# A change to a kernel

A Trainium2 kernel in raw Bass. Each change is traced through the code before it is run; then its result is given, and at the end why.

## The inputs

From the reference program:

~~~python
D_MODEL = 1024
BATCH = 1
SEQ = 128
DEPTH = 2
DEC_BATCH = 1
DEC_SEQ = 512
PAST_LEN = 256
GRID_W = 64
MLA_HEADS = D_MODEL // 128
MLA_NOPE = 64
MLA_ROPE = 32
MLA_V = 64
MLA_Q_RANK = 384
MLA_KV_RANK = 256
ROPE_BASE = 10000.0
Q_BLOCK = 128
HG_HEADS = D_MODEL // 256
HG_DK = 64
HG_DV = 64
HG_CHUNK = 16
HG_Z_CLIP = 60.0
MASK_NEG = -1e30
RW_HEADS = D_MODEL // 256
RW_HD = 64
RW_W_RANK = 64
RW_A_RANK = 64
RW_G_RANK = 128
RW_GN_EPS = 64e-5
N_EXPERTS = 16
EXPERT_FF = 1024
EC_FACTOR = 2
MLA_WIDTH = MLA_HEADS * MLA_V
HG_KW = HG_HEADS * HG_DK
HG_WIDTH = HG_HEADS * HG_DV
RW_WIDTH = RW_HEADS * RW_HD
MIX_WIDTH = MLA_WIDTH + HG_WIDTH + RW_WIDTH
MLA_COLS = MLA_Q_RANK + MLA_KV_RANK + MLA_ROPE
HG_COLS = 3 * HG_KW + 2 * HG_WIDTH
RW_COLS = 3 * RW_WIDTH + 2 * RW_W_RANK + 2 * RW_A_RANK + RW_G_RANK
IN_COLS = MLA_COLS + HG_COLS + RW_COLS
DEEPNORM_ALPHA = (2 * DEPTH) ** 0.25
DEEPNORM_BETA = (8 * DEPTH) ** -0.25
LN_EPS = 1e-5
RMS_EPS = 1e-6
~~~

The reference program's inputs, by name, type and shape:

~~~text
x_prompt: float32 [1, 128, 1024]
x_sample: float32 [1, 512, 1024]
cache_ckv: float32 [1, 2, 256, 256]
cache_krope: float32 [1, 2, 256, 32]
state_hgrn: float32 [1, 2, 2, 4, 64, 64]
state_rwkv: float32 [1, 2, 2, 4, 64, 64]
c: float32 [1, 1024]
c_ctx: float32 [1024]
ada_w: float32 [2, 1024, 6144]
ada_b: float32 [2, 6144]
w_in: float32 [2, 1024, 3104]
mla_q_norm: float32 [2, 384]
mla_w_uq: float32 [2, 384, 768]
mla_kv_norm: float32 [2, 256]
mla_w_ukv: float32 [2, 256, 1024]
hg_lb_logits: float32 [2, 2, 256]
hg_norm: float32 [2, 256]
rw_mu: float32 [2, 2, 1152]
rw_w0: float32 [2, 2, 256]
rw_w2: float32 [2, 2, 64, 256]
rw_a0: float32 [2, 2, 256]
rw_a2: float32 [2, 2, 64, 256]
rw_g2: float32 [2, 128, 256]
rw_k_k: float32 [2, 256]
rw_k_a: float32 [2, 256]
rw_r_k: float32 [2, 256]
rw_gn_w: float32 [2, 256]
rw_gn_b: float32 [2, 256]
w_out: float32 [2, 1024, 1024]
ln_g: float32 [2, 2, 1024]
ln_b: float32 [2, 2, 1024]
router: float32 [2, 1024, 16]
ex_w1: float32 [2, 16, 1024, 1024]
ex_w3: float32 [2, 16, 1024, 1024]
ex_w2: float32 [2, 16, 1024, 1024]
~~~

## The kernel

This version passes the check below. Parts that the changes do not touch are left out, as marked.

~~~python
from contextlib import ExitStack
import numpy as np
import concourse.bass as bass
from concourse import mybir
F32 = mybir.dt.float32
U32 = mybir.dt.uint32
ALU = mybir.AluOpType
ACT = mybir.ActivationFunctionType
AX = mybir.AxisListType.X
P = 128
DEPTH, DM, NPR, NSM = 2, 1024, 128, 512
NTOK = NPR + NSM
TILES = NTOK // P
KD = DM // P
PAST = 256
GRID_W = 64
NH, NOPE, ROPE, DV = 8, 64, 32, 64
QK = NOPE + ROPE
QR, KVR = 384, 256
MLA_COLS = QR + KVR + ROPE
HH, HD = 4, 64
HG0 = MLA_COLS
RW0 = HG0 + 5 * HH * HD
NRW = 9
# ... lines 25 to 27 left out
WIDE = 96
ORDER = (((0, CAPS, 0, 1), (CAPS, CAP, CAPS, 0)), ((0, CAPS, WIDE - CAPS, 1), (CAPS, CAP, 0, 0)))
C = 64
NCH = NTOK // C
ARENA = 40600
LV = 7
# ... lines 34 to 40 stand in the diff
    return n + 1 + (n >= NPR)
def constants():
# ... lines 43 to 46 left out
    for j in range(LV):
        h = 1 << j
        same = s // (2 * h) == t // (2 * h)
# ... lines 50 to 55 stand in the diff
        strict, incl = ((a < b), (a <= b)) if d == 0 else ((a > b), (a >= b))
        for r in range(2):
            rwm[r * C:(r + 1) * C, d, :C] = strict
            rwm[r * C:(r + 1) * C, d, C:] = incl
    bds = m[:, 1:7].sum(1).transpose(2, 0, 1)
    blk = (s // C == t // C).astype(np.float32)
# ... lines 62 to 77 left out
    reset[:, 0, 0::C] = 0
    reset[:, 1, C - 1::C] = 0
# ... lines 80 to 92 stand in the diff
def layout(i):
    f = lambda n: np.asarray(i[n])
# ... lines 95 to 102 stand in the diff
        "cvec": np.stack([f("c_ctx").reshape(KD, P), f("c").reshape(KD, P)], -1).transpose(1, 0, 2),
        "ada_w": f("ada_w"), "ada_b": f("ada_b"),
# ... lines 105 to 107 left out
        "w_uv": ukv[..., 1, :].reshape(DEPTH, 2, P, NH * DV).transpose(0, 2, 1, 3),
        "c_ckv": f("cache_ckv").reshape(DEPTH, PAST, KVR), "c_kr": f("cache_krope").reshape(DEPTH, PAST, ROPE),
# ... lines 110 to 117 stand in the diff
        "s_rw": f("state_rwkv").reshape(DEPTH, 2, HH, HD, HD).transpose(0, 1, 2, 4, 3).reshape(DEPTH, 2, 2, P, HD),
        "w_out": f("w_out"), "ln_g": f("ln_g"), "ln_b": f("ln_b"),
# ... lines 120 to 128 left out
class Chain:
    def __init__(self, eng, sem, at=0):
        self.eng, self.sem, self.n = eng, sem, at
    def add(self, ins):
        self.n += 1
        ins.then_inc(self.sem, 1)
        return self.n
    def join(self):
        self.eng.wait_ge(self.sem, self.n)
    def link(self, ins):
        self.add(ins)
        self.join()
def program(nc, d, o, taps=(), depth=DEPTH, stop=99):
    ctx = ExitStack()
    used = []
    with ctx:
        def sb(name, shape, dt=F32):
            return ctx.enter_context(nc.sbuf_tensor(name, shape, dt))
# ... lines 147 to 151 left out
        ident = sb("ident_sb", [P, P])
        hgm = sb("hgm_sb", [P, 2, (LV + 1) * P])
        rwm = sb("rwm_sb", [P, 2, P])
        bds = sb("bds_sb", [P, 2, P])
        blk = sb("blk_sb", [P, P])
# ... lines 157 to 160 left out
        lball = sb("lball", [P, DEPTH, 4])
        lb = sb("lb_sb", [P, 4])
# ... lines 163 to 169 stand in the diff
        mod_d = nc.dram_tensor("mod_d", (2, 6, KD, P), F32, kind="Internal").ap()
        h2_d = nc.dram_tensor("h2_d", (NTOK, DM), F32, kind="Internal").ap()
        def part(at, *shape, rows=P, dt=F32):
            n = int(np.prod(shape))
            v = arena[0:rows, at:at + n]
            if dt != F32:
                v = v.bitcast(dt)
            if len(shape) > 1:
                names = "abcdef"[:len(shape)]
                v = v.rearrange(f"p ({' '.join(names)}) -> p {' '.join(names)}", **dict(zip(names, shape)))
            return v, at + n
        hT, a0 = part(0, KD, NTOK)
# ... lines 182 to 188 stand in the diff
            c = Chain(eng, chains[kind], count[kind])
            return c
        def done(kind, c):
            count[kind] = c.n
        S = {n: sem(n) for n in ("ld_const", "tap", "st_y")}
        S.update({n: ctx.enter_context(nc.semaphore(n)) for n in ("ld_x0", "ld_x1") + EXPERT_WEIGHT_SEMS})
        with nc.Block() as block:
# ... lines 196 to 199 left out
            def _(sp):
                for dst, src in ((ident, "ident"), (blk, "blk"), (rot, "rot")):
                    sp.dma_start(dst[:, :], d[src]).then_inc(S["ld_const"], 16)
                sp.dma_start(hgm[:, :, :].rearrange("p a b -> p (a b)"), d["hgm"]).then_inc(S["ld_const"], 16)
                sp.dma_start(rwm[:, :, :].rearrange("p a b -> p (a b)"), d["rwm"]).then_inc(S["ld_const"], 16)
                sp.dma_start(bds[:, :, :].rearrange("p a b -> p (a b)"), d["bds"]).then_inc(S["ld_const"], 16)
# ... lines 206 to 208 left out
                sp.dma_start(lg.rearrange("p a b -> p (a b)"), d["lb"]).then_inc(S["ld_const"], 16)
# ... lines 210 to 250 left out
        e = Shared()
        e.nc, e.d, e.o, e.x, e.ident, e.hgm = nc, d, o, x, ident, hgm
# ... lines 253 to 259 stand in the diff
        with nc.Fori(0, depth) as l:
            e.l = l
            last = []
# ... lines 263 to 294 left out
def phase_modulation(e):
    nc, d, l, S = e.nc, e.d, e.l, e.S
# ... lines 297 to 302 left out
    ps = e.ps
    with nc.Block() as block:
        @block.sync
        def _(sp):
            e.clear_last(sp)
            sp.dma_start(brow, d["ada_b"][l].rearrange("(o n) -> o n", o=1).to_broadcast([2, 6 * DM])).then_inc(S["ld_adab"], 16)
            for n in range(NB):
                if n >= RING:
                    sp.wait_ge(S["ada_ps"], n - RING + 1)
                sp.dma_start(slot[:, n % RING], d["ada_w"][l].rearrange("(k p) n -> p k n", p=P)[:, :, n * 512:(n + 1) * 512]
# ... lines 313 to 319 stand in the diff
            sp.dma_start(mt, e.mod_d.rearrange("g s k p -> (g s k) p")).then_inc(S["mod_in"], 16)
            sp.wait_ge(S["ld_par"], 32)
        @block.tensor
        def _(pe):
# ... lines 324 to 333 left out
            nc.tensor.transpose(ps[:, 0, 0:96], mt, e.ident[0:96, 0:96]).then_inc(S["modt"], 1)
# ... lines 335 to 352 left out
def phase_project(e):
# ... lines 354 to 360 stand in the diff
    groups += [("T", c, g) for c in range(NT) for g in (1, 0)]
    groups += [("tok", t, s) for t in range(TILES) for s in range(3)]
    with nc.Block() as block:
# ... lines 364 to 373 left out
        def _(pe):
            for n, (kind, a, b) in enumerate(groups):
# ... lines 376 to 380 left out
                if kind == "x":
                    for k in range(4):
                        kk = 4 * b + k
# ... lines 384 to 397 left out
        def place(n):
# ... lines 399 to 405 stand in the diff
            return dst, ps[:, n % 8, 0:c1 - c0]
        @block.scalar
        def _(act):
            for n in range(0, len(groups), 2):
                act.wait_ge(S["pj_ps"], n + 1)
                kind, a, b = groups[n]
                if kind == "x":
                    g = 1 if a else 0
                    for k in range(4):
                        kk = 4 * b + k
                        i = nc.scalar.activation(e.hT[:, kk, a * P:(a + 1) * P], ps[:, n % 8, k * P:(k + 1) * P], ACT.Identity,
                                                 bias=e.modc[:, g, 0, kk:kk + 1], scale=e.modc[:, g, 1, kk:kk + 1])
                else:
                    dst, src = place(n)
# ... lines 420 to 445 left out
def phase_attention(e):
    nc, d, o, l, S, ps, tok = e.nc, e.d, e.o, e.l, e.S, e.ps, e.tok
# ... lines 448 to 466 left out
    units = [(h, t) for h in range(NH) for t in range(TILES)]
    U = len(units)
# ... lines 469 to 472 left out
    with nc.Block() as block:
# ... lines 474 to 543 left out
            def scores(i):
                h, t = units[i]
                if t == 0:
                    pe.wait_ge(S["qk_free"], 5 * (h + 1))
                    pe.wait_ge(S["k_rope"], 1)
                if i >= 2:
                    pe.wait_ge(S["sc_exp"], i - 1)
                elif i == 0:
                    pe.wait_ge(S["v_ev"], KT)
                c0, c1 = keys(t)
                m = nc.tensor.matmul(ps[:, 2 * (i % 2), 0:min(512, c1 - c0)], QT[:, h % 2, t * P:(t + 1) * P],
                                     Kh[:, h % 2, c0:min(c0 + 512, c1)], start=True, stop=True)
                if c1 - c0 > 512:
                    m = nc.tensor.matmul(ps[:, 2 * (i % 2) + 1, 0:c1 - c0 - 512], QT[:, h % 2, t * P:(t + 1) * P],
                                         Kh[:, h % 2, c0 + 512:c1], start=True, stop=True)
                m.then_inc(S["sc_ps"], 1)
# ... lines 560 to 654 left out
        def _(dve):
# ... lines 656 to 675 left out
            def rotate(h):
# ... lines 677 to 683 left out
                nc.vector.tensor_tensor(QT[NOPE:QK, b, NPR:NTOK], QT[NOPE:QK, b, NPR:NTOK], r1, ALU.add).then_inc(S["qk_free"], 1)
# ... lines 685 to 700 left out
            for i, (h, t) in enumerate(units):
# ... lines 702 to 711 left out
                src = ps[:, 4:6, :].rearrange("p a b -> p (a b)")
                nc.vector.tensor_copy(pT[:, i % 2, 0:c1 - c0], src[:, 0:c1 - c0]).then_inc(S["pt_sb"], 1)
# ... lines 714 to 781 stand in the diff
                             Sfin[:, dr]).then_inc(S["st_state"], 16)
            sp.wait_ge(S["st_state"], 32)
# ... lines 784 to 823 stand in the diff
                pool.wait_ge(S["lv1"], k)
# ... lines 825 to 994 stand in the diff
    "rw_kmax", "rw_krt", "rw_kn", "rw_kd", "rw_bon", "rw_E", "rw_ex", "rw_pre", "rw_G0", "rw_G", "m_ps", "l_ps",
# ... lines 996 to 999 left out
def phase_rwkv(e):
    nc, d, o, l, S, ps = e.nc, e.d, e.o, e.l, e.S, e.ps
    R = slice(0, NTOK)
    HI, LO = slice(C, P), slice(0, C)
    kk, z = e.part(e.a0, 2, NTOK)
# ... lines 1005 to 1018 left out
    Sfin, z = e.part(z, 4, 2, HD)
    yst0 = z
    Yst, z = e.part(z, 2, TILES, HH, P)
    sq, _ = e.part(yst0, NCH * HH * HD, rows=C)
# ... lines 1023 to 1030 left out
    ys, _ = e.part(e.a2, NCH, HH * HD, rows=C)
    mid, z = e.part(z, 4, NCH)
    end, z = e.part(z, 4, NCH)
# ... lines 1034 to 1037 left out
    rs, z = e.part(z, NCH * HH, rows=C)
# ... lines 1039 to 1057 left out
    with nc.Block() as block:
# ... lines 1059 to 1147 left out
                c.link(nc.gpsimd.tensor_scalar(by_chunk(T[:, 1, R]), KB[:, dp, :, 1, :], -1.0, col("ka", p), ALU.add, ALU.mult))
# ... lines 1149 to 1158 left out
                nc.gpsimd.tensor_scalar(F[:, 6 + p, R], F[:, 6 + p, R], col("rk", p), None, ALU.mult).then_inc(S["rw_bon"], 1)
# ... lines 1160 to 1329 left out
        def _(dve):
# ... lines 1331 to 1338 left out
                    v.add(nc.vector.scalar_tensor_tensor(F[:, c, c0:c1], e.rwT[:, c, q0:q0 + c1 - c0], col("mu0", c), F[:, c, c0:c1],
                                                         ALU.mult, ALU.add))
# ... lines 1341 to 1344 left out
                    v.add(nc.vector.scalar_tensor_tensor(F[:, c, c0:c1], e.rwT[:, c, q0:q0 + c1 - c0], col("mu1", c), F[:, c, c0:c1],
                                                         ALU.mult, ALU.add))
# ... lines 1347 to 1350 left out
                nc.vector.tensor_scalar(kk[:, p, R], F[:, 2 + p, R], col("kk", p), None, ALU.mult).then_inc(S["rw_k0"], 1)
# ... lines 1352 to 1439 left out
            for s, chunks in enumerate(steps):
# ... lines 1441 to 1453 left out
                if s == 1:
                    v.link(nc.vector.tensor_copy(Sm, S0b))
                    dve.sem_inc(S["rw_sfin"], 1)
                dve.sem_inc(S["sm"], 1)
                for dr in range(2):
                    dst = ys[:, chunks[dr], :]
                    src = ps[LO, 5, dr * 4 * HD:(dr + 1) * 4 * HD]
# ... lines 1461 to 1465 left out
                dve.sem_inc(S["y_ev"], 1)
            yv = ys.rearrange("p c (h v) -> p (c h) v", v=HD)
            col3 = lambda a: a.rearrange("p (n o) -> p n o", o=1).to_broadcast([C, NCH * HH, HD])
            row3 = lambda i: e.prow[LO, i:i + 1, :].to_broadcast([C, NCH, HH * HD])
# ... lines 1470 to 1472 left out
            dve.sem_inc(S["gn_c"], 1)
            dve.wait_ge(S["gn_sq"], 1)
            v.link(nc.vector.reduce_sum(rs, sq.rearrange("p (n v) -> p n v", v=HD), AX))
            dve.sem_inc(S["gn_var"], 1)
# ... lines 1477 to 1484 stand in the diff
            v.link(nc.vector.tensor_tensor(Vv, Vv, col3(mu), ALU.mult))
# ... lines 1486 to 1489 left out
            dve.sem_inc(S["rw_out"], 1)
            e.done("dve", v)
def norm_steps(e, pre, src, brow, gb, y, st, src_ready, src_sem):
    nc, S, x = e.nc, e.S, e.x
    def vector(dve, v):
        dve.wait_ge(S[pre + "ld"], 32)
        for t in range(TILES):
# ... lines 1497 to 1505 left out
            if src_sem:
                dve.sem_inc(S[src_sem], 1)
# ... lines 1508 to 1512 left out
            dve.sem_inc(S[pre + "var"], 1)
# ... lines 1514 to 1516 left out
            dve.sem_inc(S[pre + "nm"], 1)
    def scalar(act):
        for t in range(TILES):
            act.wait_ge(S[pre + "var"], t + 1)
            nc.scalar.activation(st[:, t, 14:15], st[:, t, 13:14], ACT.Sqrt, bias=e.eps[:, 1:2]).then_inc(S[pre + "sd"], 1)
# ... lines 1522 to 1544 left out
    nc, d, l, S, ps = e.nc, e.d, e.l, e.S, e.ps
# ... lines 1546 to 1635 left out
    nc, d, l, S, ps = e.nc, e.d, e.l, e.S, e.ps
    mem = expert_memory(e)
    iu, iota, iP, gP, iC, gC = (mem[k] for k in ("iu", "iota", "iP", "gP", "iC", "gC"))
    hT, z = e.part(0, KD, NTOK)
# ... lines 1640 to 1648 left out
    NG = 2 * TILES
# ... lines 1650 to 1746 left out
    nc, d, l, S, ps = e.nc, e.d, e.l, e.S, e.ps
# ... lines 1748 to 1751 left out
    hT = (hA, hB[:, :, P - WIDE:])
# ... lines 1753 to 1880 left out
            def add(i):
                for k, (t, h) in enumerate(blocks):
                    dve.wait_ge(S["sp_ps"], i * 10 + (k + 1))
                    nc.vector.tensor_tensor(yacc[:, t, h * 512:(h + 1) * 512], yacc[:, t, h * 512:(h + 1) * 512], ps[:, 6 + h, :],
                                            ALU.add).then_inc(S["sc_ev"], 1)
# ... lines 1886 to 1909 left out
    nc, S = e.nc, e.S
# ... lines 1911 to 1955 left out
~~~

## The check

Each version is built for the chip and then run in the instruction-level simulator with its race detector on. The run must end, and the outputs must be finite and agree with the reference within bounds. A version can fail by a data race, a semaphore race, a deadlock, NaN or inf, wrong values, a read of memory that it has not written, or a refusal by the build. The simulator fills memory that was never written with NaN and refuses most reads of bytes that still belong to an earlier tile. The race detector takes semaphore waits and drains, with what follows from them, as order. Queue order serves between TensorE's matmuls and transposes, except in the row-tile case below; on another engine it does not order a compute instruction's write after an earlier compute instruction's read, whatever the distance. It also counts as data races, when nothing orders them, two engines on one PSUM bank and 32-partition quadrant, reads included; two matmuls from different row tiles of one tiling mode into one bank and quadrant; and two Pool instructions in which different Q7 cores both read or both write the same 16 partitions, the cores being counted from each operand's start partition. A wait on an engine's compute instruction covers its earlier compute instructions. Most reads of SBUF or PSUM bytes last written under another tensor's name are refused, padding included.

## Change 1, to the kernel above

~~~diff
--- before.py
+++ after.py
@@ -34,7 +34,7 @@
 ALPHA = float((2 * DEPTH) ** 0.25)
 SCALE = float(QK) ** -0.5
 PAD = NTOK + 3
-TOKC = MLA_COLS + 2 * HH * HD
+TOKC = MLA_COLS + HH * HD
 HGT = 6
 WRING = 6
 def pad_at(n):
@@ -50,6 +50,8 @@
         m[0, j + 1] = same & (s % (2 * h) < h) & (t % (2 * h) >= h)
         m[1, j + 1] = m[0, j + 1].T
     hgm = m.transpose(2, 0, 1, 3).reshape(P, 2 * (LV + 1) * P)
+    far = [[i[(i % (2 << j) >= 1 << j) != (d == 1)] for j in range(LV)] for d in range(2)]
+    hgf = np.stack([np.concatenate([m[d, 0]] + [m[d, j + 1][:, far[d][j]] for j in range(LV)], 1) for d in range(2)], 1)
     rwm = np.zeros((P, 2, P), np.float32)
     a, b = np.arange(C)[:, None], np.arange(C)[None, :]
     for d in range(2):
@@ -80,13 +82,14 @@
     iota = np.broadcast_to(np.arange(NTOK, dtype=np.float32), (P, NTOK))
     base = np.broadcast_to(np.where(np.arange(CAP) < CAPS, NPR, 0).astype(np.float32), (NE, CAP))
     return {
-        "ident": np.eye(P, dtype=np.float32), "hgm": hgm, "rwm": rwm.reshape(P, -1), "bds": bds.reshape(P, -1),
+        "ident": np.eye(P, dtype=np.float32), "hgm": hgm, "hgf": hgf, "rwm": rwm.reshape(P, -1), "bds": bds.reshape(P, -1),
         "blk": blk, "rope": rope.reshape(QK, -1), "rot": rot, "reset": reset.reshape(P, -1), "iota": iota,
         "base": base,
     }
 PC = {}
 _n = 0
-for _name, _w in (("qn", 3), ("mu0", 9), ("mu1", 9), ("w0", 4), ("a0", 4), ("kk", 2), ("ka", 2), ("rk", 2)):
+for _name, _w in (("qn", 3), ("mu0", 9), ("mu1", 9), ("w0", 4), ("a0", 4), ("kk", 2), ("ka", 2), ("rk", 2),
+                   ("hn", 2)):
     PC[_name] = _n
     _n += _w
 NPC = _n
@@ -95,8 +98,9 @@
     cols = lambda a: a.reshape(DEPTH, -1, P).transpose(0, 2, 1)
     w = f("w_in").reshape(DEPTH, KD, P, -1)
     tch = [HG0 + P * n for n in (0, 1)] + [HG0 + 2 * HH * HD + P * n for n in range(4)] + [RW0 + P * n for n in range(NRW)]
+    tch += [HG0 + 4 * HH * HD + P * n for n in (0, 1)]
     w_t = np.stack([w[:, :, :, c:c + P] for c in tch], 1).transpose(0, 1, 3, 2, 4)
-    tok = np.concatenate([w[..., :MLA_COLS], w[..., HG0 + 256:HG0 + 512], w[..., HG0 + 1024:HG0 + 1280]], -1)
+    tok = np.concatenate([w[..., :MLA_COLS], w[..., HG0 + 256:HG0 + 512]], -1)
     ukv = f("mla_w_ukv").reshape(DEPTH, 2, P, NH, 2, NOPE)
     out = {
         "x": np.concatenate([f("x_prompt").reshape(NPR, DM), f("x_sample").reshape(NSM, DM)], 0),
@@ -110,8 +114,8 @@
         "lb": f("hg_lb_logits").reshape(DEPTH * 4, P).T,
         "pcol": np.concatenate([cols(f(n)) for n in
                                 ("mla_q_norm",)] + [cols(f("rw_mu")[:, 0]), cols(f("rw_mu")[:, 1])] +
-                               [cols(f(n)) for n in ("rw_w0", "rw_a0", "rw_k_k", "rw_k_a", "rw_r_k")], -1),
-        "prow": np.concatenate([f(n) for n in ("mla_kv_norm", "hg_norm", "rw_gn_w", "rw_gn_b")], -1),
+                               [cols(f(n)) for n in ("rw_w0", "rw_a0", "rw_k_k", "rw_k_a", "rw_r_k", "hg_norm")], -1),
+        "prow": np.concatenate([f(n) for n in ("mla_kv_norm", "rw_gn_w", "rw_gn_b")], -1),
         "w_wa": np.stack([f("rw_w2"), f("rw_a2")], 1).reshape(DEPTH, 2, P, HH * HD).transpose(0, 2, 1, 3),
         "w_g2": f("rw_g2"),
         "s_hg": f("state_hgrn").reshape(DEPTH, 2, 2, P, HD),
@@ -163,7 +167,7 @@
         oml = sb("oml", [P, 4])
         modc = sb("modc", [P, 2, 6, KD])
         pcol = sb("pcol_sb", [P, NPC])
-        prow = sb("prow_sb", [P, 4, 256])
+        prow = sb("prow_sb", [P, 3, 256])
         eps = sb("eps_sb", [P, 3])
         arena = sb("arena", [P, ARENA])
         ps = ctx.enter_context(nc.psum_tensor("ps", [P, 8, 512], F32))
@@ -182,7 +186,8 @@
         mixT = hT
         hgT, a1 = part(a0, HGT, NTOK)
         rwT, a2 = part(a1, NRW, PAD)
-        tok, FREE = part(a2, TILES, TOKC)
+        tok, z = part(a2, TILES, TOKC)
+        gT, FREE = part(z, 2, NTOK)
         chains = {k: sem(k + "_chain") for k in ("dve", "act", "pool", "pe")}
         count = dict.fromkeys(chains, 0)
         def chain(kind, eng):
@@ -253,7 +258,7 @@
         e.rwm, e.bds, e.blk, e.rope, e.rot, e.reset = rwm, bds, blk, rope, rot, reset
         e.scT, e.lball, e.lb, e.oml, e.modc, e.pcol = scT, lball, lb, oml, modc, pcol
         e.prow, e.eps, e.ps, e.mod_d, e.h2_d, e.part = prow, eps, ps, mod_d, h2_d, part
-        e.hT, e.mixT, e.hgT, e.rwT, e.tok, e.a0 = hT, mixT, hgT, rwT, tok, a0
+        e.hT, e.mixT, e.hgT, e.rwT, e.tok, e.gT, e.a0 = hT, mixT, hgT, rwT, tok, gT, a0
         e.a1, e.a2, e.FREE, e.chains, e.count, e.chain = a1, a2, FREE, chains, count, chain
         e.done = done
         clear_all()
@@ -313,7 +318,7 @@
                              ).then_inc(S[f"ld_ada{n % RING}"], 16)
             sp.dma_start(e.pcol[:, :], d["pcol"][l]).then_inc(S["ld_par"], 16)
             sp.dma_start(e.prow[:, :, :].rearrange("p a b -> p (a b)"),
-                         d["prow"][l].rearrange("(o n) -> o n", o=1).to_broadcast([P, 1024])).then_inc(S["ld_par"], 16)
+                         d["prow"][l].rearrange("(o n) -> o n", o=1).to_broadcast([P, 3 * 256])).then_inc(S["ld_par"], 16)
             sp.wait_ge(S["ada_row"], NB)
             sp.dma_start(e.mod_d.rearrange("g s k p -> g (s k p)"), mrow).then_inc(S["mod_out"], 16)
             sp.wait_ge(S["mod_out"], 16)
@@ -354,7 +359,7 @@
     nc, d, l, S, ps = e.nc, e.d, e.l, e.S, e.ps
     tokw, z = e.part(e.FREE, KD, TOKC)
     ring, z = e.part(z, WRING, KD, P)
-    NT = HGT + NRW
+    NT = HGT + NRW + 2
     spans = ((0, 512), (512, MLA_COLS), (MLA_COLS, TOKC))
     groups = [("x", t, h) for t in range(TILES) for h in range(2)]
     NX = len(groups)
@@ -399,7 +404,12 @@
             kind, a, b = groups[n]
             if kind == "T":
                 c0, c1 = (NPR, NTOK) if b else (0, NPR)
-                dst = e.hgT[:, a, c0:c1] if a < HGT else e.rwT[:, a - HGT, pad_at(c0):pad_at(c0) + c1 - c0]
+                if a < HGT:
+                    dst = e.hgT[:, a, c0:c1]
+                elif a < HGT + NRW:
+                    dst = e.rwT[:, a - HGT, pad_at(c0):pad_at(c0) + c1 - c0]
+                else:
+                    dst = e.gT[:, a - HGT - NRW, c0:c1]
             else:
                 c0, c1 = spans[b]
                 dst = e.tok[:, a, c0:c1]
@@ -714,68 +724,90 @@
             output(U - 1)
             e.done("dve", v)
 HGRN_SEMS = (
-    "st_state", "ld_hg", "hg_q", "hg_z", "hg_e", "hg_prep", "lv0", "lv1", "at_ps", "at_sb", "oh_ps", "ou_sb",
-    "kr_ps", "kr_sb", "kv_ps", "st_new", "hg_state", "hg_o", "hg_sq", "hg_ss", "hg_rt", "hg_on", "ho_ps", "ho_ev",
+    "st_state", "ld_hg", "hg_mask", "hg_zero", "hg_s0", "hg_q", "hg_z", "hg_e", "hg_prep", "hg_kl0", "lv0", "lv1", "at_ps", "at_sb",
+    "oh_ps", "ou_sb", "kr_ps", "kr_sb", "kv_ps", "st_new", "hg_state", "hg_g", "hg_o", "hg_sq", "hg_ss", "hg_rt", "hg_on",
 )
 def phase_hgrn(e):
     nc, d, o, l, S, ps, tok = e.nc, e.d, e.o, e.l, e.S, e.ps, e.tok
+    HP = P // 2
     q = e.hgT[:, 0:2, :]
     f = e.hgT[:, 2:6, :]
-    vcol, gcol = MLA_COLS, MLA_COLS + HH * HD
+    qz = e.mixT[:, 4:8, :].rearrange("p (a b) n -> p a b n", a=2)
+    oT = tok[:, :, 0:2 * P].rearrange("p t (a n) -> p t a n", a=2)
+    vcol = MLA_COLS
     kT, z = e.part(e.FREE, 4, NTOK)
-    QL, KL, Pb, Rb, KRt, Sst = [], [], [], [], [], []
+    QL, QF, KL, KR, Pb, Rb, KRt, Sst = [], [], [], [], [], [], [], []
     for _ in range(2):
-        v, z = e.part(z, LV + 1, 2, P); QL.append(v)
-        v, z = e.part(z, LV, 2, P); KL.append(v)
+        v, z = e.part(z, LV, 2, 2, HP); QL.append(v)
+        v, z = e.part(z, 2, P); QF.append(v)
+        v, z = e.part(z, LV - 1, 2, P); KL.append(v)
+        v, z = e.part(z, 2, P); KR.append(v)
         v, z = e.part(z, 2, P); Pb.append(v)
         v, z = e.part(z, 2, P); Rb.append(v)
         v, z = e.part(z, 2, P); KRt.append(v)
-        v, z = e.part(z, 2, 2, HD); Sst.append(v)
+        v, z = e.part(z, 2, 2, 2, HD); Sst.append(v)
     Sfin, z = e.part(z, 2, 2, HD)
     Ft, z = e.part(z, 2 * TILES, 2)
-    am, z = e.part(z, 2, (LV + 1) * P)
-    oS, z = e.part(z, TILES, HH * HD)
-    ssq, z = e.part(z, TILES * HH)
+    am, z = e.part(z, 2, 4 * (LV + 2) * HP)
+    hgf, z = e.part(z, 2, (LV + 2) * HP)
     assert z <= ARENA, z
+    sq = kT[:, 0:2, :].rearrange("p a n -> p (a n)").rearrange("p (t a n) -> p t a n", t=TILES, a=2)
+    rs = kT[:, 2:4, :]
+    og = am[:, 0, 0:2 * NTOK].rearrange("p (a n) -> p a n", a=2)
     units = [(0, 0), (0, 1), (1, 0), (4, 1), (2, 0), (3, 1), (3, 0), (2, 1), (4, 0), (1, 1)]
     U = len(units)
     last = ((4, 0), (1, 1))
-    def levels(eng, c, u):
+    NG = 5
+    parts = ((0, P), (P, NTOK))
+    def halves(a, h, s):
+        return a.rearrange("p a (n s h) -> p a n s h", s=2, h=h)[:, :, :, s, :]
+    def levels(eng, c, u, tile_free):
         t, dr = units[u]
         cols = slice(t * P, (t + 1) * P)
-        Pd, Rd = Pb[dr], Rb[dr]
+        Pd, Rd, k = Pb[dr], Rb[dr], kT[:, 2 * dr:2 * dr + 2, cols]
         c.add(eng.tensor_copy(Pd, f[:, 2 * dr:2 * dr + 2, cols]))
         c.link(eng.memset(Rd, 1.0))
+        yield
         near, far = (0, 1) if dr == 0 else (1, 0)
-        yield
-        for j in range(LV + 1):
+        for j in range(LV):
             h = 1 << j
-            i = c.add(eng.tensor_tensor(QL[dr][:, j], q[:, :, cols], Pd, ALU.mult))
-            yield
+            n = P // (2 * h)
+            for a in range(2):
+                c.add(eng.tensor_tensor(
+                    QL[dr][:, j, a].rearrange("p b (n h) -> p b n h", h=h),
+                    qz[:, a, :, cols].rearrange("p b (n s h) -> p b n s h", s=2, h=h)[:, :, :, far, :],
+                    halves(Pd, h, far)[:, a:a + 1].to_broadcast([P, 2, n, h]), ALU.mult))
+                yield
             if j:
-                c.add(eng.tensor_tensor(KL[dr][:, j - 1], kT[:, 2 * dr:2 * dr + 2, cols], Rd, ALU.mult))
+                c.add(eng.tensor_tensor(halves(KL[dr][:, j - 1], h, near), halves(k, h, near), halves(Rd, h, near), ALU.mult))
                 yield
             c.join()
-            if j == LV:
-                end = P - 1 if dr == 0 else 0
-                c.link(eng.tensor_copy(Ft[:, u, :], Pd[:, :, end:end + 1].rearrange("p a b -> p (a b)")))
-                break
-            Pv = Pd.rearrange("p a (n s h) -> p a n s h", s=2, h=h)
-            Rv = Rd.rearrange("p a (n s h) -> p a n s h", s=2, h=h)
-            n = P // (2 * h)
             edge = h - 1 if dr == 0 else 0
-            c.link(eng.tensor_tensor(Rv[:, :, :, near, :], Rv[:, :, :, near, :],
-                                     Pv[:, :, :, far, edge:edge + 1].to_broadcast([P, 2, n, h]), ALU.mult))
+            c.link(eng.tensor_tensor(halves(Rd, h, near), halves(Rd, h, near),
+                                     halves(Pd, h, far)[:, :, :, edge:edge + 1].to_broadcast([P, 2, n, h]), ALU.mult))
             yield
-            c.link(eng.tensor_tensor(Pv[:, :, :, far, :], Pv[:, :, :, far, :],
-                                     Pv[:, :, :, near, edge:edge + 1].to_broadcast([P, 2, n, h]), ALU.mult))
+            c.link(eng.tensor_tensor(halves(Pd, h, far), halves(Pd, h, far),
+                                     halves(Pd, h, near)[:, :, :, edge:edge + 1].to_broadcast([P, 2, n, h]), ALU.mult))
             yield
+        tile_free()
+        end = P - 1 if dr == 0 else 0
+        c.add(eng.tensor_copy(Ft[:, u, :], Pd[:, :, end:end + 1].rearrange("p a b -> p (a b)")))
+        c.add(eng.tensor_tensor(KR[dr], k, Rd, ALU.mult))
+        yield
+        c.link(eng.tensor_tensor(QF[dr], q[:, :, cols], Pd, ALU.mult))
+    def bank(g):
+        w = 512 if g < 4 else 256
+        return ps[:, g, 0:w], slice(512 * g, 512 * g + w)
     with nc.Block() as block:
         @block.sync
         def _(sp):
             e.clear_last(sp)
+            sp.dma_start(hgf, d["hgf"]).then_inc(S["hg_mask"], 16)
+            sp.wait_ge(S["hg_s0"], 1)
             for dr in range(2):
-                sp.dma_start(Sst[dr][:, 1], d["s_hg"][l, dr].rearrange("a p v -> p a v")).then_inc(S["ld_hg"], 16)
+                for b in range(2):
+                    sp.dma_start(Sst[dr][b * HD:(b + 1) * HD, 1, :, b, :],
+                                 d["s_hg"][l, dr, :, b * HD:(b + 1) * HD, :].rearrange("a p v -> p a v")).then_inc(S["ld_hg"], 16)
             sp.wait_ge(S["hg_state"], 2)
             for dr in range(2):
                 sp.dma_start(o["n_hg"][0, l, dr].rearrange("(a b) k v -> a (b k) v", a=2).rearrange("a p v -> p a v"),
@@ -784,40 +816,51 @@
         @block.scalar
         def _(act):
             a = e.chain("act", act)
-            nc.scalar.activation(q, q, ACT.Silu).then_inc(S["hg_q"], 1)
-            a.add(nc.scalar.activation(tok[:, :, gcol:gcol + HH * HD], tok[:, :, gcol:gcol + HH * HD], ACT.Silu))
-            act.wait_ge(S["hg_z"], 1)
-            nc.scalar.activation(kT, f, ACT.Exp, scale=-1.0).then_inc(S["hg_e"], 1)
+            for i, (c0, c1) in enumerate(parts):
+                act.wait_ge(S["hg_z"], i + 1)
+                a.add(nc.scalar.activation(kT[:, :, c0:c1], f[:, :, c0:c1], ACT.Sigmoid, scale=-1.0))
+                a.join()
+                nc.scalar.activation(f[:, :, c0:c1], f[:, :, c0:c1], ACT.Sigmoid).then_inc(S["hg_e"], 1)
+                if i == 0:
+                    act.wait_ge(S["hg_zero"], 1)
+                for b in range(2):
+                    r = slice(b * HD, (b + 1) * HD)
+                    a.add(nc.scalar.activation(qz[r, :, b, c0:c1], q[r, :, c0:c1], ACT.Silu))
+                a.join()
+                nc.scalar.activation(q[:, :, c0:c1], q[:, :, c0:c1], ACT.Silu).then_inc(S["hg_q"], 1)
             for u, (t, dr) in enumerate(units):
                 if (t, dr) in last:
                     continue
                 act.wait_ge(S["kr_ps"], u + 1)
                 if u >= 2:
                     act.wait_ge(S["kv_ps"], u - 1)
-                nc.scalar.activation(KRt[dr], ps[:, 6, 0:2 * P].rearrange("p (a b) -> p a b", a=2), ACT.Copy
+                nc.scalar.activation(KRt[dr], ps[:, 7, 0:2 * P].rearrange("p (a b) -> p a b", a=2), ACT.Copy
                                      ).then_inc(S["kr_sb"], 1)
+            nc.scalar.activation(e.gT, e.gT, ACT.Silu).then_inc(S["hg_g"], 1)
             act.wait_ge(S["hg_o"], 1)
-            nc.scalar.activation(QL[0][:, 0:5].rearrange("p a b c -> p (a b c)"), oS.rearrange("p a b -> p (a b)"),
-                                 ACT.Square).then_inc(S["hg_sq"], 1)
-            act.wait_ge(S["hg_ss"], 1)
-            nc.scalar.activation(ssq, ssq, ACT.Sqrt, bias=e.eps[:, 0:1], scale=1.0 / HD).then_inc(S["hg_rt"], 1)
-            for t in range(TILES):
-                act.wait_ge(S["ho_ps"], t + 1)
-                nc.scalar.activation(e.mixT[:, 4:6, t * P:(t + 1) * P], ps[:, t % 4, 0:2 * P].rearrange("p (k n) -> p k n", k=2),
-                                     ACT.Copy).then_inc(S["ho_ev"], 1)
+            nc.scalar.activation(sq, oT, ACT.Square).then_inc(S["hg_sq"], 1)
+            for p in range(2):
+                act.wait_ge(S["hg_ss"], p + 1)
+                nc.scalar.activation(rs[:, p, :], ps[:, 2 * p:2 * p + 2, :].rearrange("p a b -> p (a b)")[:, 0:NTOK], ACT.Sqrt,
+                                     bias=e.eps[:, 0:1], scale=1.0 / HD).then_inc(S["hg_rt"], 1)
             e.done("act", a)
         @block.gpsimd
         def _(pool):
             c = e.chain("pool", pool)
-            pool.wait_ge(S["hg_prep"], 1)
-            pool.wait_ge(S["hg_q"], 1)
+            nc.gpsimd.memset(qz, 0.0).then_inc(S["hg_zero"], 1)
+            nc.gpsimd.memset(KL[0], 0.0).then_inc(S["hg_kl0"], 1)
+            c.add(nc.gpsimd.memset(KL[1], 0.0))
+            c.join()
             k = 0
             for u, (t, dr) in enumerate(units):
                 if dr == 0:
                     continue
+                if k < 2:
+                    pool.wait_ge(S["hg_prep"], k + 1)
+                    pool.wait_ge(S["hg_q"], k + 1)
                 if k:
-                    pool.wait_ge(S["oh_ps"], HH * (u - 1))
-                for _ in levels(nc.gpsimd, c, u):
+                    pool.wait_ge(S["at_ps"], NG * (u - 1))
+                for _ in levels(nc.gpsimd, c, u, lambda: pool.wait_ge(S["oh_ps"], u - 1) if k else None):
                     pass
                 k += 1
                 nc.gpsimd.memset(Rb[1][:, 0, 0:1], 1.0).then_inc(S["lv1"], 1)
@@ -825,170 +868,175 @@
             e.done("pool", c)
         @block.tensor
         def _(pe):
-            kr = [0]
-            def att(i):
-                u, h = divmod(i, HH)
+            def scores(u):
                 t, dr = units[u]
                 cols = slice(t * P, (t + 1) * P)
-                hp, r = h // 2, slice(HD * (h % 2), HD * (h % 2) + HD)
-                if h == 0:
-                    pe.wait_ge(S[f"lv{dr}"], u // 2 + 1)
-                if i >= 2:
-                    pe.wait_ge(S["at_sb"], i - 1)
-                for j in range(LV + 1):
-                    lhs = kT[r, 2 * dr + hp, cols] if j <= 1 else KL[dr][r, j - 2, hp, :]
-                    rhs = q[r, hp, cols] if j == 0 else QL[dr][r, j - 1, hp, :]
-                    m = nc.tensor.matmul(ps[:, 2 * (i % 2) + j // 4, (j % 4) * P:(j % 4 + 1) * P], lhs, rhs, start=True, stop=True)
-                m.then_inc(S["at_ps"], 1)
-            def out(i):
-                u, h = divmod(i, HH)
+                def level(hp, j, dst):
+                    nc_k = kT[:, 2 * dr + hp, cols] if j == 1 else KL[dr][:, j - 2, hp, :]
+                    return nc.tensor.matmul(dst, nc_k, QL[dr][:, j - 1, hp].rearrange("p b n -> p (b n)"), start=True, stop=True)
+                pe.wait_ge(S[f"lv{dr}"], u // 2 + 1)
+                for g in range(NG):
+                    if u:
+                        pe.wait_ge(S["at_sb"], NG * (u - 1) + g + 1)
+                    if g < 4:
+                        two = ps[:, g, :].rearrange("p (b n) -> p b n", b=2)
+                        if g % 2 == 0:
+                            nc.tensor.matmul(two[:, :, 0:P], kT[:, 2 * dr + g // 2, cols], qz[:, g // 2, :, cols], start=True, stop=True)
+                            where = ((1, P), (2, P + HP))
+                        else:
+                            where = tuple((3 + n, n * HP) for n in range(4))
+                        for j, at in where:
+                            m = level(g // 2, j, two[:, :, at:at + HP])
+                    else:
+                        for hp in range(2):
+                            m = level(hp, LV, ps[:, g, hp * P:(hp + 1) * P])
+                    m.then_inc(S["at_ps"], 1)
+            def out(u):
                 t, dr = units[u]
-                hp, r = h // 2, slice(HD * (h % 2), HD * (h % 2) + HD)
-                if h == 0 and u:
-                    pe.wait_ge(S["ou_sb"], 2 * u)
-                dst = ps[:, 4 + h % 2, hp * HD:(hp + 1) * HD]
-                pe.wait_ge(S["at_sb"], i + 1)
-                for j in range(LV + 1):
-                    m = nc.tensor.matmul(dst, am[:, i % 2, j * P:(j + 1) * P], tok[:, t, vcol + h * HD:vcol + (h + 1) * HD],
-                                         start=j == 0, stop=j == LV and t == 0)
+                k = u // 2
+                if u >= 2:
+                    pe.wait_ge(S["ou_sb"], u - 1)
                 if t:
-                    k = u // 2
-                    if h == 0:
-                        if k == 1:
-                            pe.wait_ge(S["ld_hg"], 32)
-                        else:
-                            pe.wait_ge(S["st_new"], u - 1)
-                    m = nc.tensor.matmul(dst, QL[dr][r, LV, hp, :], Sst[dr][r, k % 2, hp, :], start=False, stop=True)
+                    if k == 1:
+                        pe.wait_ge(S["ld_hg"], 64)
+                    else:
+                        pe.wait_ge(S["st_new"], u - 1)
+                for hp in range(2):
+                    whole = ps[:, 5 + u % 2, hp * P:(hp + 1) * P]
+                    if t:
+                        nc.tensor.matmul(whole, Sst[dr][:, k % 2, hp].rearrange("p b v -> p (b v)"), QF[dr][:, hp, :],
+                                         start=True, stop=False)
+                    pe.wait_ge(S["at_sb"], NG * (u + 1))
+                    for b in range(2):
+                        r = slice(b * HD, (b + 1) * HD)
+                        h = 2 * hp + b
+                        vals = tok[:, t, vcol + h * HD:vcol + (h + 1) * HD]
+                        at = 2 * hp * 512 + b * 256
+                        nc.tensor.matmul(whole[r], vals, am[:, u % 2, at:at + P], start=t == 0, stop=False)
+                        for j in range(1, LV + 1):
+                            hf = 1 << (j - 1)
+                            at = (2 * hp * 512 + b * 256 + P + (j - 1) * HP if j <= 2 else
+                                  (2 * hp + 1) * 512 + b * 256 + (j - 3) * HP if j < LV else 4 * 512 + h * HP)
+                            m = nc.tensor.matmul(whole[r].rearrange("p (n s h) -> p n s h", s=2, h=hf)[:, :, 1 - dr, :], vals,
+                                                 am[:, u % 2, at:at + HP], start=False, stop=j == LV)
                 m.then_inc(S["oh_ps"], 1)
-            for i in range(U * HH):
-                u, h = divmod(i, HH)
-                t, dr = units[u]
-                att(i)
-                if h == 0 and (t, dr) not in last:
-                    if kr[0]:
-                        pe.wait_ge(S["kr_sb"], kr[0])
+            for u, (t, dr) in enumerate(units):
+                scores(u)
+                if (t, dr) not in last:
+                    if u:
+                        pe.wait_ge(S["st_new"], u)
                     for a in range(2):
-                        m = nc.tensor.transpose(ps[:, 6, a * P:(a + 1) * P], KL[dr][:, LV - 1, a, :], e.ident[:, :])
+                        m = nc.tensor.transpose(ps[:, 7, a * P:(a + 1) * P], KR[dr][:, a, :], e.ident[:, :])
                     m.then_inc(S["kr_ps"], 1)
-                if i:
-                    out(i - 1)
-                if h == 1 and (t, dr) not in last:
-                    kr[0] += 1
-                    pe.wait_ge(S["kr_sb"], kr[0])
-                    if kr[0] > 1:
-                        pe.wait_ge(S["st_new"], kr[0] - 1)
+                if u:
+                    out(u - 1)
+                if (t, dr) not in last:
+                    pe.wait_ge(S["kr_sb"], u + 1)
                     for hh in range(HH):
-                        m = nc.tensor.matmul(ps[HD * (hh % 2):HD * (hh % 2) + HD, 7, (hh // 2) * HD:(hh // 2 + 1) * HD],
+                        m = nc.tensor.matmul(ps[HD * (hh % 2):HD * (hh % 2) + HD, 7, 2 * P + (hh // 2) * HD:2 * P + (hh // 2 + 1) * HD],
                                              KRt[dr][:, hh // 2, HD * (hh % 2):HD * (hh % 2) + HD],
                                              tok[:, t, vcol + hh * HD:vcol + (hh + 1) * HD], start=True, stop=True)
                     m.then_inc(S["kv_ps"], 1)
-            out(U * HH - 1)
-            for t in range(TILES):
-                pe.wait_ge(S["hg_on"], 1)
-                if t >= 4:
-                    pe.wait_ge(S["ho_ev"], t - 3)
-                for k in range(2):
-                    m = nc.tensor.transpose(ps[:, t % 4, k * P:(k + 1) * P], oS[:, t, k * P:(k + 1) * P], e.ident[:, :])
-                m.then_inc(S["ho_ps"], 1)
+            out(U - 1)
+            pe.wait_ge(S["hg_sq"], 1)
+            for p in range(2):
+                nc.tensor.matmul(ps[:, 2 * p, :], e.blk[:, :], sq[:, 0:4, p, :], start=True, stop=True)
+                nc.tensor.matmul(ps[:, 2 * p + 1, 0:P], e.blk[:, :], sq[:, 4, p, :], start=True, stop=True
+                                 ).then_inc(S["hg_ss"], 1)
         @block.vector
         def _(dve):
             v = e.chain("dve", dve)
-            nc.vector.tensor_scalar(f, f, 60.0, -60.0, ALU.min, ALU.max).then_inc(S["hg_z"], 1)
-            dve.wait_ge(S["hg_e"], 1)
-            v.link(nc.vector.tensor_scalar(f, kT, 1.0, None, ALU.add))
-            v.link(nc.vector.reciprocal(f, f))
-            v.link(nc.vector.tensor_tensor(kT, kT, f, ALU.mult))
-            for c in range(4):
-                v.add(nc.vector.scalar_tensor_tensor(f[:, c, :], kT[:, c, :], e.lb[:, c:c + 1], f[:, c, :], ALU.mult, ALU.add))
-            v.join()
-            for c in range(4):
-                m = nc.vector.tensor_scalar(kT[:, c, :], kT[:, c, :], e.oml[:, c:c + 1], None, ALU.mult)
-                if c < 3:
-                    v.add(m)
-            v.join()
-            m.then_inc(S["hg_prep"], 1)
-            dve.wait_ge(S["hg_prep"], 1)
-            dve.wait_ge(S["hg_q"], 1)
+            for c0, c1 in parts:
+                nc.vector.tensor_scalar(f[:, :, c0:c1], f[:, :, c0:c1], 60.0, -60.0, ALU.min, ALU.max).then_inc(S["hg_z"], 1)
+                if c0 == 0:
+                    for dr in range(2):
+                        v.add(nc.vector.memset(Sst[dr], 0.0))
+                    v.join()
+                    dve.sem_inc(S["hg_s0"], 1)
+            def prepare(i):
+                c0, c1 = parts[i]
+                dve.wait_ge(S["hg_e"], i + 1)
+                for c in range(4):
+                    v.add(nc.vector.tensor_scalar(f[:, c, c0:c1], f[:, c, c0:c1], e.oml[:, c:c + 1], e.lb[:, c:c + 1], ALU.mult, ALU.add))
+                    v.add(nc.vector.tensor_scalar(kT[:, c, c0:c1], kT[:, c, c0:c1], e.oml[:, c:c + 1], None, ALU.mult))
+                v.join()
+                dve.sem_inc(S["hg_prep"], 1)
             def run_levels(u):
-                if u:
-                    dve.wait_ge(S["oh_ps"], HH * (u - 1))
-                for _ in levels(nc.vector, v, u):
+                if u < 4:
+                    dve.wait_ge(S["hg_q"], u // 2 + 1)
+                if u == 0:
+                    dve.wait_ge(S["hg_kl0"], 1)
+                for _ in levels(nc.vector, v, u, lambda: dve.wait_ge(S["oh_ps"], u - 1) if u else None):
                     yield
                 nc.vector.memset(Rb[0][:, 0, 0:1], 1.0).then_inc(S["lv0"], 1)
                 dve.wait_ge(S["lv0"], u // 2 + 1)
             def collect(u):
                 t, dr = units[u]
-                dve.wait_ge(S["oh_ps"], HH * (u + 1))
-                seen = t in [x for x, _ in units[:u]]
-                if seen:
-                    dve.wait_ge(S["ou_sb"], 2 * u)
-                for b in range(2):
-                    src = ps[:, 4 + b, 0:2 * HD].rearrange("p (a v) -> p a v", a=2)
-                    dst = oS[:, t, :].rearrange("p (a b v) -> p a b v", a=2, b=2)[:, :, b, :]
-                    if seen:
-                        nc.vector.tensor_tensor(dst, dst, src, ALU.add).then_inc(S["ou_sb"], 1)
-                    else:
-                        nc.vector.tensor_copy(dst, src).then_inc(S["ou_sb"], 1)
+                dve.wait_ge(S["oh_ps"], u + 1)
+                src = ps[:, 5 + u % 2, 0:2 * P].rearrange("p (a n) -> p a n", a=2)
+                if t in [x for x, _ in units[:u]]:
+                    dve.wait_ge(S["ou_sb"], u)
+                    nc.vector.tensor_tensor(oT[:, t], oT[:, t], src, ALU.add).then_inc(S["ou_sb"], 1)
+                else:
+                    nc.vector.tensor_copy(oT[:, t], src).then_inc(S["ou_sb"], 1)
+            def state(u):
+                t, dr = units[u]
+                k = u // 2
+                dve.wait_ge(S["kv_ps"], u + 1)
+                dve.wait_ge(S[f"lv{dr}"], k + 1)
+                src = ps[:, 7, 2 * P:2 * P + 2 * HD].rearrange("p (a b) -> p a b", a=2)
+                if t == 0:
+                    v.link(nc.vector.tensor_copy(Sfin[:, dr], src))
+                    dve.sem_inc(S["hg_state"], 1)
+                else:
+                    dve.wait_ge(S["ld_hg"], 64)
+                    for a in range(2):
+                        for b in range(2):
+                            r = slice(b * HD, (b + 1) * HD)
+                            v.add(nc.vector.scalar_tensor_tensor(Sst[dr][r, (k + 1) % 2, a, b], Sst[dr][r, k % 2, a, b],
+                                                                 Ft[r, u, a:a + 1], src[r, a], ALU.mult, ALU.add))
+                    v.join()
+                dve.sem_inc(S["st_new"], 1)
+            prepare(0)
             for _ in run_levels(0):
                 pass
-            ns = 0
+            prepare(1)
+            dve.wait_ge(S["hg_mask"], 16)
+            nxt = None
             for u, (t, dr) in enumerate(units):
-                nxt = run_levels(u + 1) if dr == 1 and u + 1 < U else None
-                for h in range(HH):
-                    i = u * HH + h
-                    dve.wait_ge(S["at_ps"], i + 1)
-                    if i >= 2:
-                        dve.wait_ge(S["oh_ps"], i - 1)
-                    nc.vector.tensor_tensor(am[:, i % 2, :], ps[:, 2 * (i % 2):2 * (i % 2) + 2, :].rearrange("p a b -> p (a b)"),
-                                            e.hgm[:, dr, :], ALU.mult).then_inc(S["at_sb"], 1)
-                    if h == 0 and u:
-                        collect(u - 1)
-                    if h == 2 and (t, dr) not in last:
-                        ns += 1
-                        dve.wait_ge(S["kv_ps"], ns)
-                        v.join()
-                        if dr == 0:
-                            dve.wait_ge(S["lv0"], u // 2 + 1)
-                        else:
-                            dve.wait_ge(S["lv1"], u // 2 + 1)
-                        k = u // 2
-                        src = ps[:, 7, 0:2 * HD].rearrange("p (a b) -> p a b", a=2)
-                        if t == 0:
-                            m = nc.vector.tensor_copy(Sfin[:, dr], src)
-                            m.then_inc(S["st_new"], 1)
-                            dve.wait_ge(S["st_new"], ns)
-                            dve.sem_inc(S["hg_state"], 1)
-                        else:
-                            dve.wait_ge(S["ld_hg"], 32)
-                            dve.wait_ge(S["st_new"], ns - 1)
-                            for a in range(2):
-                                m = nc.vector.scalar_tensor_tensor(Sst[dr][:, (k + 1) % 2, a], Sst[dr][:, k % 2, a],
-                                                                   Ft[:, u, a:a + 1], src[:, a], ALU.mult, ALU.add)
-                                if a == 0:
-                                    v.add(m)
-                            v.join()
-                            m.then_inc(S["st_new"], 1)
-                    if nxt and h < HH - 1:
-                        for _ in range(12):
-                            if next(nxt, "end") == "end":
-                                nxt = None
-                                break
-                if nxt:
+                for g in range(NG):
+                    dve.wait_ge(S["at_ps"], NG * u + g + 1)
+                    if g == 0 and u >= 2:
+                        dve.wait_ge(S["oh_ps"], u - 1)
+                    src, at = bank(g)
+                    m0, m1, rep = ((0, 256, 2), (256, 512, 2))[g % 2] if g < 4 else (512, 576, 4)
+                    nc.vector.tensor_tensor(am[:, u % 2, at].rearrange("p (b n) -> p b n", b=rep), src.rearrange("p (b n) -> p b n", b=rep),
+                                            hgf[:, dr:dr + 1, m0:m1].to_broadcast([P, rep, m1 - m0]), ALU.mult
+                                            ).then_inc(S["at_sb"], 1)
+                if dr == 0 and u + 2 < U:
+                    nxt = run_levels(u + 2)
+                    for _ in range(14):
+                        next(nxt)
+                if u:
+                    collect(u - 1)
+                if (t, dr) not in last:
+                    state(u)
+                if dr == 1 and nxt:
                     for _ in nxt:
                         pass
+                    nxt = None
             collect(U - 1)
-            dve.wait_ge(S["ou_sb"], 2 * U)
+            dve.wait_ge(S["ou_sb"], U)
             dve.sem_inc(S["hg_o"], 1)
-            ov = oS.rearrange("p t (h v) -> p (t h) v", v=HD)
-            dve.wait_ge(S["hg_sq"], 1)
-            nc.vector.reduce_sum(ssq, QL[0][:, 0:5].rearrange("p a b c -> p (a b c)").rearrange("p (n v) -> p n v", v=HD), AX
-                                 ).then_inc(S["hg_ss"], 1)
-            v.link(nc.vector.tensor_tensor(oS, oS, e.prow[:, 1:2, :].to_broadcast([P, TILES, HH * HD]), ALU.mult))
-            v.link(nc.vector.tensor_tensor(oS, oS, tok[:, :, gcol:gcol + HH * HD], ALU.mult))
-            dve.wait_ge(S["hg_rt"], 1)
-            v.link(nc.vector.reciprocal(ssq, ssq))
-            nc.vector.tensor_tensor(ov, ov, ssq.rearrange("p (n o) -> p n o", o=1).to_broadcast([P, TILES * HH, HD]), ALU.mult
-                                    ).then_inc(S["hg_on"], 1)
+            dve.wait_ge(S["hg_g"], 1)
+            tiled = lambda a: a.rearrange("p (t n) -> p t n", t=TILES)
+            for p in range(2):
+                v.add(nc.vector.scalar_tensor_tensor(tiled(og[:, p, :]), tiled(e.gT[:, p, :]), e.pcol[:, PC["hn"] + p:PC["hn"] + p + 1],
+                                                     oT[:, :, p, :], ALU.mult, ALU.mult))
+            for p in range(2):
+                dve.wait_ge(S["hg_rt"], p + 1)
+                v.link(nc.vector.reciprocal(rs[:, p, :], rs[:, p, :]))
+                nc.vector.tensor_tensor(e.mixT[:, 4 + p, :], og[:, p, :], rs[:, p, :], ALU.mult).then_inc(S["hg_on"], 1)
             e.done("dve", v)
 RWKV_SEMS = (
     "ld_rw", "rw_om", "rw_f0", "rw_feat", "rw_th", "rw_k0", "rw_ksq", "lo_ps", "lo_ev", "vt_ps", "vt_ev", "kn_ps",
@@ -1477,8 +1525,8 @@
             dve.wait_ge(S["gn_rt"], 1)
             v.link(nc.vector.reciprocal(rs, rs))
             v.link(nc.vector.tensor_tensor(yv, yv, col3(rs), ALU.mult))
-            v.link(nc.vector.tensor_tensor(ys, ys, row3(2), ALU.mult))
-            v.link(nc.vector.tensor_tensor(ys, ys, row3(3), ALU.add))
+            v.link(nc.vector.tensor_tensor(ys, ys, row3(1), ALU.mult))
+            v.link(nc.vector.tensor_tensor(ys, ys, row3(2), ALU.add))
             dve.wait_ge(S["bo_ps"], 1)
             v.link(nc.vector.tensor_copy(mu, ps[LO, 7, 0:NCH * HH]))
             Vv = Vc.rearrange("p c (h v) -> p (c h) v", v=HD)
~~~

### Trace

1. Inventory, in the diff's order.
- `TOKC` goes from 1184 to 928.
- Constants gain `far` and `hgf`.
- `PC` gains `hn`. `w_t` gains two gate chunks, `tok` loses them, and `prow` loses `hg_norm`.
- `prow` becomes [P,3,256], and `gT` [2,640] follows `tok`.
- The `prow` broadcast is resized. `NT` becomes 17, and `place` gains a third branch.
- HGRN: new semaphores. `qz` lies in mixT 4:8 and `oT` in tok columns 0:256. QL is halved, and QF, KR and a zero-padded Sst are new. Scores use banks 0-4, output banks 5/6, kr and kv bank 7. The norm works on the transposed layout, with its sums through `blk`.
- RWKV rows become 1 and 2.

2. Space. a0=5120, a1=8960, a2=14747. tok takes 4640 (19387) and gT 1280, so FREE=20667, which equals the old 14747+5920. In HGRN, kT ends at 23227. Each direction takes 1792+256+1536+256+256+256+256+512=5120, so two end at 33467. Sfin 33723, Ft 33743, am (4608) 38351, hgf (1152) 39503. The limit is 40600, so 4388 bytes per partition remain. It fits.

3. Parameters. `hn` is at 3+9+9+4+4+2+2+2=35, and `hg_norm` is concatenated last in `pcol`. The prow order is now kv, gn_w, gn_b, and RWKV uses `row3(1)` and `row3(2)`. Chunks 15 and 16 of `w_t` are the columns from HG0+1024, and `place` sends `a - 15` to gT. The ring lines are left out.

4. Mask. `hgf` has 128+7*64=576 columns, which is (LV+2)*HP. For d=0, `far` picks the second halves; for d=1, the first. `levels` has far=1 for dr 0 and far=0 for dr 1, and `out` indexes `1 - dr`, so all three agree. The array `i` comes from left-out lines.

5. Score layout. Even g: each 256-block b holds full 0:128, level 1 at 128 and level 2 at 192; the mask slice is 0:256, twice. Odd g: levels 3-6 at 0, 64, 128, 192; mask 256:512. g=4: level 7 at hp*128+b*64, mask 512:576, four times. In `out`, level 2 of h=3 reads 2*512+256+128+64=1472, and scores put it in bank 2, b=1, offset 192: 1024+256+192=1472. Level 7 is at 2048+h*64. All columns read were written.

6. Does a K=128 product mix two heads? `memset(qz, 0.0)` precedes ACT through `hg_zero`, and ACT fills only rows b*HD of copy b. QL derives from qz, so the other head contributes zero. Sst is zeroed before `hg_s0`, and only diagonal blocks are loaded or updated, so QF may be full height.

7. Are KL's unwritten halves NaN? Both KL are memset. DVE waits for `hg_kl0` at u=0 and Pool joins its own. Later writes touch only near halves, so the far ones stay zero. Level 1 uses kT, where R is 1.

8. Gate formula. f becomes sigmoid*oml+lb; the old lb*(1-s)+s is the same. kT is sigmoid(-z)*oml. `a.join()` separates the kT read of f from its overwrite, and the qz reads of q from q's. `prepare` waits for `hg_e`.

9. Start of the loops. SP waits for `hg_s0`, and DVE gives it after the first clip. ACT part 0 needs hg_z 1 and `hg_zero`. DVE `run_levels(0)` needs hg_q 1. Pool unit 1 needs hg_prep 1 and hg_q 1. Units 2 and 3, the first in the sample, wait for hg_q 2; DVE has run `prepare(1)` and Pool waits for hg_prep 2. PE gets qz and kT through `lv0`/`lv1`, whose incrementers waited.

10. Trip u=0. PE fills banks 0-4, transposes KR[0] and waits for kr_sb 1. ACT gives it, then PE gives kv_ps 1. DVE masks five groups, starts `run_levels(2)` for 14 of more than 30 yields, and runs `state(0)`: Sfin, st_new 1. Starting QL[0] again is safe because at_ps 5 was awaited. At u=1, PE waits for at_sb 1..5 bank by bank, st_new 1, then `out(0)`; DVE collects 0, waits for kv_ps 2, and drains unit 2 with oh_ps 1 already met. No circle appears.

11. Middle trip, u=4 (t=2, dr 0, k=2). DVE waits for oh_ps 3 before am[0], so `out(2)` has read it. `out(4)` waits for ou_sb 3, so bank 5 was collected for unit 2, and for st_new 3, which covers `state(2)` writing slot 0. `state(4)` writes slot 1, read last by `out(2)`; `collect(3)` saw oh_ps 4. Pool at u=5 waits for at_ps 20 before QL[1] and oh_ps 4 before QF[1] and KR[1]; unit 3's scores, transpose and out are then past.

12. Last trip. Units 8 and 9 are in `last`, so state, kr and kv stop at 8, contiguous with `u + 1`. `out(8)` waits for st_new 7 and `out(9)` for st_new 8, both reached. Nxt is None at u=9.

13. Bank 7. The PE transpose waits for st_new u, after DVE joined its kv reads. PE kv waits for kr_sb u+1, after ACT's read. So no two engines meet there. Banks 5/6 alternate behind ou_sb. Banks 0-4 are released one by one by at_sb.

14. Written bits. For t>0 the Sst matmul has start=True over 128 partitions and all later ones accumulate. The hp=1 start clears the bank's bits, as the Trainium skill says in "PSUM — Partial Sum Buffer", but hp=0 is finished by then and its data stay. For t=0 each b starts on its own two quadrants, full width, before the strided levels. All have K=128, so no second row tile arises.

15. Same-engine write after read, on DVE and Pool. In `levels`, `c.join()` stands before R changes, and each R and P update is linked. The next unit's Pd copy follows the linked QF. `collect` waits for ou_sb u when it adds. The Sst updates are joined. The Rb marker is awaited through lv0/lv1. Sixteen-partition ownership is unaffected, since every Pool operand starts at partition 0.

16. Tail. `sq` and `rs` overlay kT. ACT writes them after `hg_o`, which follows oh_ps 10, itself behind lv1 5, so Pool and PE reads are past. Sq is [t,a,n], and `sq[:, 0:4, p, :]` gives 512 columns plus 128 for t=4. Banks 0-3 were released by at_sb 50. `og` overlays am[0], read by PE before oh_ps 10. The link on the reciprocal joins the og writes. The mixT write falls on qz, whose readers precede `hg_o`.

17. Operand legality. DVE and Pool patterns have at most three free dimensions, and the PSUM reads have one tensor from PSUM. Matmul outputs [P,2,64] or [64,n,h] meet two-dimensional moving operands of equal count; the Trainium skill does not say whether the builder wants equal ranks, so a build risk remains. The longest output is 512 fp32, one bank.

18. Weighing. No race, cycle or index fault was found. The riskiest new access is the overlay of `oT`, `sq` and `og` on older data, closed by `dve.wait_ge(S["oh_ps"], u + 1)` in `collect(U - 1)` before `hg_o`. What remains is matmul rank and left-out project lines. The forecast is a pass.

Verdict before the run: it passes the check (chance of passing: 80 in 100).

### Result

The version passed the check.

## Why change 1 passed

A near version failed with a semaphore race:

~~~text
SemaphoreRace: SP (I-9625) waits for semaphore $166 hg_zero >= 1, which can be met by Pool (I-3182) (incremented it to 1) and also by DVE (I-4181) (incremented it to 2): on hardware the wait may pass after either.
~~~

From that version to this one:

~~~diff
--- before.py
+++ after.py
@@ -725,5 +725,5 @@
             e.done("dve", v)
 HGRN_SEMS = (
-    "st_state", "ld_hg", "hg_mask", "hg_zero", "hg_q", "hg_z", "hg_e", "hg_prep", "hg_kl0", "lv0", "lv1", "at_ps", "at_sb",
+    "st_state", "ld_hg", "hg_mask", "hg_zero", "hg_s0", "hg_q", "hg_z", "hg_e", "hg_prep", "hg_kl0", "lv0", "lv1", "at_ps", "at_sb",
     "oh_ps", "ou_sb", "kr_ps", "kr_sb", "kv_ps", "st_new", "hg_state", "hg_g", "hg_o", "hg_sq", "hg_ss", "hg_rt", "hg_on",
 )
@@ -804,5 +804,5 @@
             e.clear_last(sp)
             sp.dma_start(hgf, d["hgf"]).then_inc(S["hg_mask"], 16)
-            sp.wait_ge(S["hg_zero"], 1)
+            sp.wait_ge(S["hg_s0"], 1)
             for dr in range(2):
                 for b in range(2):
@@ -823,5 +823,5 @@
                 nc.scalar.activation(f[:, :, c0:c1], f[:, :, c0:c1], ACT.Sigmoid).then_inc(S["hg_e"], 1)
                 if i == 0:
-                    act.wait_ge(S["hg_zero"], 2)
+                    act.wait_ge(S["hg_zero"], 1)
                 for b in range(2):
                     r = slice(b * HD, (b + 1) * HD)
@@ -953,5 +953,5 @@
                         v.add(nc.vector.memset(Sst[dr], 0.0))
                     v.join()
-                    dve.sem_inc(S["hg_zero"], 1)
+                    dve.sem_inc(S["hg_s0"], 1)
             def prepare(i):
                 c0, c1 = parts[i]
~~~

The easiest break was the clearing at the start of HGRN. Pool zeroes `qz` and DVE zeroes both `Sst` buffers, with nothing ordering the two. SP loads the state into slot 1 of `Sst`, so it needs the DVE memsets. ACT writes its SiLU results into `qz`, so it needs Pool's.

The near version counted both on `hg_zero`. SP's `sp.wait_ge(S["hg_zero"], 1)` could be met by Pool's increment alone, before `v.join()` had covered the `Sst` memsets. The message names exactly this pair: Pool took the semaphore to 1 and DVE to 2. In the other order DVE's increment would have met the wait. A late memset could then wipe loaded state, a likely consequence, not run.

In this version `dve.sem_inc(S["hg_s0"], 1)` follows the join and is the only increment of `hg_s0` before SP's wait. `act.wait_ge(S["hg_zero"], 1)` can be met only by `nc.gpsimd.memset(qz, 0.0)`. Each wait now has one producer. The rule comes from the check and the message: a wait must not be one that an increment it did not count can also meet, unless that increment is ordered after the wait or after the increments that the wait counted.

The simulator pass settles nothing about the chip.

The trace in hindsight. The forecast was right. Steps 6 and 9 decided this point: they name `hg_s0`, its DVE producer after the `Sst` zeroing, and `hg_zero` for `qz`. They did not ask whether either semaphore had a second incrementer, and step 18 ranked the tail overlays as riskier.

Step 1 is false in "QL is halved". Each level has half the columns but two head copies, 2*2*64 = 256 words, as before. `QL` goes from 8*256 = 2048 to 7*256 = 1792 words per direction, the figure step 2 uses.

Step 18 is false for `oT`. The wait in `collect(U - 1)` comes before the writes of `sq` and `og`, but `oT` is written from `collect(0)` on, so that wait cannot close its overlay. Within HGRN the values read from `tok` start at `vcol` = 672, past the columns 0:256 of `oT`; the earlier readers of those columns belong to phases before this one.

Steps 3 and 4 rested partly on left-out lines for the weight ring and for `i`. The pass settles step 17's doubt about operand ranks and those left-out lines, as far as the check reaches.

To carry over. When a change adds initial memsets on two engines, check for each waiter that its wait counts every increment of its semaphore, or that the semaphore is raised only by the engine that clears the bytes it needs, or that any other increment is ordered after that engine's or after the wait; without such an order, a low threshold on a shared count does not say which memset finished.
